# A change to a kernel

A Trainium2 kernel in Tile. Each change is traced through the code before it is run; then its result is given, and at the end why.

## The inputs

From the reference program:

~~~python
D_MODEL = 1024
BATCH = 1
SEQ = 1024
DEPTH = 1
DEC_BATCH = 8
DEC_SEQ = 16
PAST_LEN = 512
CHUNK = 64
Q_BLOCK = 128
A_HEADS = 4
A_QK_DIM = 64
A_V_DIM = 128
A_WIDTH = A_HEADS * A_V_DIM
R_HEADS = 4
R_K_DIM = 128
R_V_DIM = 128
R_WIDTH = R_HEADS * R_V_DIM
D_FF = 2816
CONV_W = 3
N_BUCKETS = 32
MAX_DISTANCE = 128
ROPE_BASE = 10000.0
EPS = 1e-6
NEG_INF = -1e30
kernel_name = 'hymba_diffattn_retnet_convffn_adaln_step'
_first_inputs = setup_inputs
_narrow_inputs = setup_inputs
~~~

The reference program's inputs, by name, type and shape:

~~~text
x_prompt: float32 [1, 1024, 1024]
x_sample: float32 [8, 16, 1024]
cache_k: float32 [1, 8, 512, 4, 128]
cache_v: float32 [1, 8, 512, 4, 128]
state_ret: float32 [1, 8, 4, 128, 128]
state_conv: float32 [1, 8, 2, 5632]
c_prompt: float32 [1, 1024]
c_sample: float32 [8, 1024]
w_ada: float32 [1, 1024, 6144]
b_ada: float32 [1, 6144]
g_mix: float32 [1, 1024]
w_in: float32 [1, 1024, 3584]
lambda_q1: float32 [1, 64]
lambda_k1: float32 [1, 64]
lambda_q2: float32 [1, 64]
lambda_k2: float32 [1, 64]
g_sub_a: float32 [1, 128]
g_sub_r: float32 [1, 128]
w_out: float32 [1, 1024, 1024]
g_ffn: float32 [1, 1024]
w_up: float32 [1, 1024, 5632]
w_conv: float32 [1, 3, 5632]
b_conv: float32 [1, 5632]
w_down: float32 [1, 2816, 1024]
rel_bias: float32 [32, 4]
g_final: float32 [1024]
~~~

## The kernel

This version passes the check below. Parts that the changes do not touch are left out, as marked.

~~~python
from contextlib import ExitStack
import concourse.bass as bass
import concourse.tile as tile
from concourse import mybir
from concourse._compat import with_exitstack
F32 = mybir.dt.float32
F32R = mybir.dt.float32r
BF16 = mybir.dt.bfloat16
ACTF = mybir.ActivationFunctionType
ALU = mybir.AluOpType
AX = mybir.AxisListType
PSUM = bass.MemoryType.PSUM
D = 1024
SEQ = 1024
NB = 8
TD = 16
PAST = 512
NT = 9
NTOK = 1152
NH = 4
DFF = 2816
NFT = DFF // 128
# ... lines 23 to 26 left out
UW = 2 + SEQ + NB * (TD + 2)
YW = UW - 2
C_ID, C_J, C_J16, C_SELD, C_SEL, C_HALF, C_SUM = 0, 128, 256, 384, 512, 768, 770
C_W = 802
R_DP, R_QP, R_KP, R_KE, R_KO, R_DS, R_QE, R_QO = 0, 512, 1024, 1028, 1032, 1036, 1548, 2060
R_P, R_W = 1036, 2572
QA, KA, VA, QR, KR, VR, GR = 0, 512, 1024, 1536, 2048, 2560, 3072
MARKS = []
@with_exitstack
def body(ctx: ExitStack, tc: tile.TileContext, i):
    nc = tc.nc
    mk = lambda l: MARKS.append((int(nc.get_next_instruction_name().split('-')[1]), l))
    V, S, G, T = nc.vector, nc.scalar, nc.gpsimd, nc.tensor
    gam = [1.0 - 2.0 ** (-5.0 - h) for h in range(NH)]
    def pool(name, bufs=1, **kw):
        return tc.tile_pool(name=name, bufs=bufs, **kw)
    def split(hi, lo, src):
        S.copy(hi, src)
        V.tensor_tensor(out=lo, in0=src, in1=hi.bitcast(F32), op=ALU.subtract)
    def mm3(out, sh, sl, mh, ml, first, last):
        T.matmul(out, lhsT=sh, rhs=mh, start=first, stop=False)
# ... lines 48 to 54 stand in the diff
    d_x1 = tc.dram_tile([NTOK, D], F32, name="d_x1")
    d_on = tc.dram_tile([NTOK, 512], F32, name="d_on")
    d_b = tc.dram_tile([NH, 384], F32, name="d_b")
    cst = ctx.enter_context(pool("cst"))
    ident_all = cst.tile([128, C_W], F32, name="ident_all")
    nc.sync.dma_start(ident_all, i["cpack"])
    ident = ident_all[:, C_ID:C_ID + 128]
    anti = ident_all[:, C_J:C_J + 128]
    anti16 = ident_all[:, C_J16:C_J16 + 128]
# ... lines 64 to 86 left out
    aux = wst.enter_context(pool("stg", side="right"))
    wp = wst.enter_context(pool("w", side="right"))
    def w4(shape, dt, name):
        return wp.tile(shape, dt, tag="w4", bufs=6, name=name)
    psd = ctx.enter_context(pool("psd", space=PSUM))
    def dn():
        return psd.tile([128, 512], F32, tag="dn", bufs=2, name="dn")
    def tp():
        return psd.tile([128, 4, 128], F32, tag="tp", bufs=2, name="tp")
# ... lines 96 to 100 left out
        V.tensor_scalar(out=r, in0=ss, scalar1=1.0 / dim, scalar2=EPS, op0=ALU.mult, op1=ALU.add)
        G.tensor_tensor(out=r, in0=r, in1=nhalf[:, 0:n], op=ALU.pow)
        return r
    def load_w(base, c, tiles=None):
        a, b = tiles or ([w4([128, 4, 256], F32R, "w") for _ in range(2)] for _ in range(2))
        if len(a) == 1:
            a, b = ([x_[0][:, 0:4], x_[0][:, 4:8]] for x_ in (a, b))
        for q in range(4):
            raw = wp.tile([128, 2, 256], F32, tag="raw", bufs=3, name="raw")
            nc.sync.dma_start(raw, w_in[q * 256:(q + 1) * 256, base + c:base + c + 256]
                              .rearrange("(k p) f -> p k f", p=128))
            sl = slice(q % 2 * 2, q % 2 * 2 + 2)
            split(a[q // 2][:, sl], b[q // 2][:, sl], raw)
        return [(a[k // 4][:, k % 4], b[k // 4][:, k % 4]) for k in range(8)]
    def load_wt(base, c):
        a, b = (w4([128, 8, 128], F32R, "w") for _ in range(2))
        for q in range(2):
            raw = wp.tile([128, 4, 128], F32, tag="raw", bufs=3, name="raw")
            nc.sync.dma_start(raw, w_in[q * 512:(q + 1) * 512, base + c:base + c + 128]
                              .rearrange("(k p) f -> p k f", p=128))
            split(a[:, 4 * q:4 * q + 4], b[:, 4 * q:4 * q + 4], raw)
        return a, b
    def with_extra(pl):
        def f():
            t_ = [pl.tile([128, 4, 256], F32R, tag="wx", bufs=2, name="w") for _ in range(2)]
# ... lines 126 to 141 stand in the diff
        if can() and units[0][2] is None:
            units[0][2] = units[0][0]()
    def later(ns, fn):
        pend.append((prog["now"] + ns, fn))
    def step():
        while pend and pend[0][0] <= prog["now"]:
# ... lines 148 to 169 left out
    def drain(done):
        while prog["done"] < done and (units or prog["cur"]):
            step()
        prog["bal"] = 0.0
    def drain_all():
        while units or prog["cur"]:
# ... lines 176 to 187 stand in the diff
            V.tensor_tensor(out=sg.rearrange("p (a d) -> p a d", d=64), in0=ps_.rearrange("p (a d) -> p a d", d=64),
                            in1=cs[:, 0].unsqueeze(1).to_broadcast([128, 4, 64]), op=ALU.mult)
            V.scalar_tensor_tensor(out=tm[:, :, 0], in0=pv[:, :, 1], scalar=-1.0, in1=sb, op0=ALU.mult, op1=ALU.mult)
            V.tensor_tensor(out=tm[:, :, 1], in0=pv[:, :, 0], in1=sb, op=ALU.mult)
            G.tensor_tensor(out=sg, in0=sg, in1=tm.rearrange("p h a d -> p (h a d)"), op=ALU.add)
        elif pfx == "gr":
            S.activation(out=sg, in_=ps_, func=ACTF.Silu)
        elif t % 2:
            S.copy(sg, ps_)
        else:
            V.tensor_copy(sg, ps_)
        nc.scalar.dma_start(d, sg)
    def dst_of(pfx, c):
        if pfx == "v":
            a, b = i["v_prompt"], i["v_sample"]
# ... lines 203 to 210 stand in the diff
        r = rstd_of(pl, ss, n, 128)
        V.tensor_tensor(out=src, in0=src, in1=r.unsqueeze(2).to_broadcast([128, n, 128]), op=ALU.mult)
    with ExitStack() as st:
        ps = st.enter_context(pool("ps0", space=PSUM))
        sp = st.enter_context(pool("start"))
        mk('start')
        c_sb = sp.tile([32, D], F32, tag="x", bufs=3, name="c_sb")
        V.memset(c_sb, 0.0)
        nc.sync.dma_start(c_sb[0:1], i["c_prompt"])
        nc.sync.dma_start(c_sb[1:9], i["c_sample"])
        S.activation(out=c_sb, in_=c_sb, func=ACTF.Silu)
        cT = sp.tile([128, 8, 32], F32, name="cT")
        pt = tp().rearrange("p a b -> p (a b)")[:, 0:256].rearrange("p (k r) -> p k r", k=8)
        for k in range(8):
            T.transpose(pt[:, k], c_sb[:, k * 128:(k + 1) * 128], ident[0:32, 0:32])
# ... lines 226 to 239 left out
        for src, n, dst in ((rows1, 106, cv1), (rows2, 88, cv2), (rows3, 48, cv3)):
# ... lines 241 to 246 left out
        for t in order:
            xt = sp.tile([128, D], F32, tag="x", bufs=3, name="xt")
            nc.sync.dma_start(xt, xrow(t))
            ss = sp.tile([128, 1], F32, tag="ss", bufs=3, name="ss")
            jk = sp.tile([128, D], BF16, tag="jk", bufs=1, name="jk")
# ... lines 252 to 262 left out
        def ada_third(th):
# ... lines 264 to 269 left out
            for k in range(8):
                w_ = []
                for q in range(2):
                    w_.append(sp.tile([128, 1024], F32, tag="wa", bufs=4, name="wa"))
                    c0 = th * 2048 + q * 1024
# ... lines 275 to 288 left out
        w0 = load_w(VA, 0)
        acc = [dn(), dn()] + [ps.tile([128, 512], F32, name=f"acc{a_}") for a_ in range(3)]
        def ada_k(kt):
            wa = []
            for s_ in range(2):
                if kt % 2:
                    w_ = w4([128, 8, 128], F32, "wa")
                else:
                    w_ = sp.tile([128, 8, 128], F32, tag="wa", bufs=4, name="wa")
                c0 = s_ * D + kt * 128
# ... lines 299 to 324 left out
        def acc_k(kt):
            for t in range(NT):
                ps_ = acc[t // 2][:, t % 2 * 256:t % 2 * 256 + 256]
                first = kt == 0 and t % 2 == 0
                T.matmul(ps_, lhsT=hs(hhi, kt, t), rhs=w0[kt][0], start=first, stop=False, skip_group_check=True)
                T.matmul(ps_, lhsT=hs(hhi, kt, t), rhs=w0[kt][1], start=False, stop=False, skip_group_check=True)
                T.matmul(ps_, lhsT=hs(hlo, kt, t), rhs=w0[kt][0], start=False, stop=(kt == 7), skip_group_check=True)
        for kt in range(8):
            ada_k(kt)
            if kt:
                acc_k(kt - 1)
        acc_k(7)
        for t in range(NT):
            evac("v", 0, t, acc[t // 2][:, t % 2 * 256:t % 2 * 256 + 256])
        mk('ada12')
        lv = sp.tile([128, 4, 64], F32, name="lv")
        for n_, nm in enumerate(("lambda_q1", "lambda_k1", "lambda_q2", "lambda_k2")):
            src = i[nm]
            nc.sync.dma_start(lv[:, n_], bass.AP(src.tensor, src.offset, [[0, 128], [1, 64]]))
        lp = sp.tile([128, 2, 64], F32, name="lp")
        V.tensor_tensor(out=lp, in0=lv[:, 0::2], in1=lv[:, 1::2], op=ALU.mult)
        ls = sp.tile([128, 2], F32, name="ls")
        V.tensor_reduce(out=ls, in_=lp, op=ALU.add, axis=AX.X)
        S.activation(out=ls, in_=ls, func=ACTF.Exp)
        V.tensor_tensor(out=nlam, in0=ls[:, 1:2], in1=ls[:, 0:1], op=ALU.subtract)
# ... lines 350 to 356 stand in the diff
        pb = ps.tile([128, 512], F32, tag="pa", bufs=1, name="pb")
        T.matmul(pb[0:NH, 0:384], lhsT=rb, rhs=oh, start=True, stop=True)
        bv = sp.tile([NH, 384], F32, name="bv")
        V.tensor_copy(bv, pb[0:NH, 0:384])
        nc.sync.dma_start(d_b, bv)
        pv = ada_third(1)
        put(mB[1], pv, 2)
        pv = ada_third(2)
        put(mA[1], pv, 0)
        scale1(mA[1], g_ffn)
        mk('A0')
        wx = with_extra(sp)
        add_dense("v", VA, 256, wx)
        add_dense("vr", VR, 0)
        add_dense("vr", VR, 256, wx)
        add_dense("kr", KR, 0)
        drain_all()
    prog["done"] = 0
    man = ExitStack()
    man.enter_context(tc.manual_schedule(engines={mybir.EngineType.PE}))
    with ExitStack() as st:
# ... lines 378 to 382 left out
        def build_nb():
            for h in range(NH):
                hk = ap.tile([128, 256], F32, tag="t2", bufs=2, name="hk")
# ... lines 386 to 402 left out
        def dense_t(nm, h, w_):
# ... lines 404 to 408 left out
            L, H = slice(0, 64), slice(64, 128)
            for blk in range(3):
                n = 384 if blk < 2 else 256
                sl = slice(blk * 384, blk * 384 + n)
                pb = dn()
                for k in range(8):
                    mm3(pb[:, 0:384], a[:, k], b[:, k], hhi[:, k, blk * 384:blk * 384 + 384],
                        hlo[:, k, blk * 384:blk * 384 + 384], k == 0, k == 7)
                    yield 480
                if nm == "q":
                    qs = tl["qs"]
                    for x_, z_, hf in ((L, H, 0), (H, L, 1)):
                        S.activation(out=qs[x_, hf, sl], in_=pb[x_, 0:n], func=ACTF.Copy, scale=0.125)
# ... lines 422 to 430 stand in the diff
                khi, klo = tl["khi"], tl["klo"]
                for x_, z_, hf in ((L, H, 0), (H, L, 1)):
                    S.copy(khi[x_, hf, sl], pb[x_, 0:n])
                    V.tensor_tensor(out=klo[x_, hf, sl], in0=pb[x_, 0:n], in1=khi[x_, hf, sl].bitcast(F32),
                                    op=ALU.subtract)
                    G.tensor_copy(khi[z_, hf, sl], khi[x_, hf, sl])
# ... lines 437 to 482 left out
        def weighted(h, vt, qb, e, sm, pTs):
            if qb % 4 == 0:
                o4s[0] = ap.tile([128, 4, 128], F32, tag="o4", bufs=2, name="o4")
            o4 = o4s[0]
# ... lines 487 to 493 left out
        def heads_out(h, qb, o4):
            p_ = tp()
            for n in range(4):
                T.transpose(p_[:, n], o4[:, n], ident)
            om = ap.tile([128, 512], F32, tag="t2", bufs=2, name="om")
            S.activation(out=om, in_=p_.rearrange("p a b -> p (a b)"), func=ACTF.Copy, scale=g_sa)
            nc.sync.dma_start(d_m[h, :, qb // 4 * 512:qb // 4 * 512 + 512], om)
        F1, F3 = 1000, 800
        mk('qk')
        for h in range(NH):
            add_t("k", KA, h)
            add_t("q", QA, h)
        def spare():
            return [[ap.tile([128, 8, 256], F32R, tag=z_, bufs=2, name="w")] for z_ in ("khi", "klo")]
# ... lines 508 to 510 left out
        drain(2)
        vt = load_v(0)
        cur = (0, vt, 0) + scores(0, kqs[0], 0)
        for n_ in range(8 * NH):
            h, qb = divmod(n_, 8)
            mk('attn%d' % h)
            nxt = None
            if n_ < 8 * NH - 1:
                h2, qb2 = divmod(n_ + 1, 8)
                if qb2 == 0:
# ... lines 521 to 533 stand in the diff
        mk('dec')
# ... lines 535 to 553 stand in the diff
            kcs[b] = dp.tile([128, 4, 512], F32, tag="kc", bufs=2, name="kc")
            nc.sync.dma_start(kcs[b], i["cache_k"][b].rearrange("(n p) f -> p n f", p=128))
        def load_vc(b):
            vc = dp.tile([128, 4, 512], F32, tag="vc", bufs=2, name="vc")
            vn = dp.tile([TD, 512], F32, tag="vn", bufs=1, name="vn")
# ... lines 559 to 575 left out
        def dscore(b, KT):
            s_ = pva.tile([128, 1024], F32, tag="sc", bufs=2, name="sc")
            for (c0, c1) in ((0, 512), (512, 528)):
                for h in range(NH):
                    T.matmul(s_[32 * h:32 * h + 32, c0:c1], lhsT=qbd[:, h, b].rearrange("p a t -> p (a t)"),
                             rhs=KT[:, h, c0:c1], start=True, stop=True, skip_group_check=True)
            sm = dp.tile([128, 4], F32, tag="sm", bufs=3, name="sm")
            nk = PAST + TD
            V.tensor_tensor(out=s_[:, 384:nk], in0=s_[:, 384:nk], in1=nbs, op=ALU.add)
            V.tensor_reduce(out=sm[:, 0:1], in_=s_[:, 0:nk], op=ALU.max, axis=AX.X, negate=True)
# ... lines 586 to 592 stand in the diff
            pT = dp.tile([128, 5, 128], F32, tag="pT", bufs=2, name="pT")
            p_ = tp()
            for n in range(4):
                T.matmul(p_[:, n], lhsT=e[:, n * 128:n * 128 + 128], rhs=dm, start=True, stop=True)
            S.copy(pT[:, 0:4], p_)
# ... lines 598 to 601 left out
        def dout(b, pT):
            if b % 4 == 0:
                o4s[0] = dp.tile([128, 4, 128], F32, tag="o4", bufs=1, name="o4")
            o4 = o4s[0]
            vc, vn = vcs.pop(b)
            po = tp().rearrange("p a b -> p (a b)")
            for n in range(5):
                for h in range(NH):
                    lt = pT[:, n, 32 * h:32 * h + 32] if n < 4 else pT[0:TD, 4, 32 * h:32 * h + 32]
                    rt = vc[:, n, h * 128:h * 128 + 128] if n < 4 else vn[:, h * 128:h * 128 + 128]
                    T.matmul(po[32 * h:32 * h + 32, 0:128], lhsT=lt, rhs=rt, start=(n == 0), stop=(n == 4),
# ... lines 613 to 619 stand in the diff
            for n in range(4):
                T.transpose(p_[:, n], o4[:, n], ident)
            for n in range(4):
                S.activation(out=om[:, :, b - 3 + n],
# ... lines 624 to 636 stand in the diff
            if b < NB:
                if b + 1 < NB:
# ... lines 639 to 650 left out
        while pend:
            fill(500)
        drain(10)
        nc.sync.dma_start(d_m[0:4, :, SEQ:NTOK].rearrange("h p c -> p h c"), om.rearrange("p h b t -> p h (b t)"))
# ... lines 655 to 676 stand in the diff
        G.tensor_tensor(out=on, in0=on, in1=sg, op=ALU.mult)
        return raw, on
    def pro2(raw, on):
        p_ = tp()
        for h in range(NH):
            T.transpose(p_[:, h], on[:, h * 128:(h + 1) * 128], ident)
        S.activation(out=raw[:, 4:8], in_=p_, func=ACTF.Copy, scale=g_sr)
        mh = c1.tile([128, 8, 128], F32R, tag="mh", bufs=2, name="mh")
        ml = c1.tile([128, 8, 128], F32R, tag="ml", bufs=2, name="ml")
        split(mh, ml, raw)
        return mh, ml
    with ExitStack() as st:
        mk('ret')
        rp = st.enter_context(pool("ret"))
        pr_ = st.enter_context(pool("psr", space=PSUM))
        def rt():
            return pr_.tile([128, 4, 128], F32, tag="r", bufs=4, name="rt")
        rc = rp.tile([128, R_P], F32, name="rc")
        nc.sync.dma_start(rc, i["rpack"][:, 0:R_P])
        stt = rp.tile([128, NH, 128], F32, name="state")
# ... lines 697 to 703 stand in the diff
        lds = {}
        def load_t(t):
            rows = slice(t * 128, (t + 1) * 128)
            ld = {}
            for n_ in ("qr", "kr", "vr"):
                ld[n_] = rp.tile([128, NH, 128], F32, tag="ld" + n_, bufs=2, name="ld")
                nc.sync.dma_start(ld[n_].rearrange("p h d -> p (h d)"), d_r[n_][rows])
            lds[t] = ld["qr"], ld["kr"], ld["vr"]
        def rflip(t):
            q, k, v = lds[t]
            pq = rt()
            for h in range(NH):
                T.transpose(pq[:, h], q[:, h], ident)
            QT = rp.tile([128, NH, 128], F32, tag="QT", bufs=2, name="QT")
            S.copy(QT, pq)
# ... lines 719 to 725 stand in the diff
                T.transpose(pk[:, h], k[:, h], ident)
            KT = rp.tile([128, NH, 128], F32, tag="KT", bufs=2, name="KT")
            S.copy(KT, pk)
            kd = []
            for off in ((R_KP,) if t < 8 else (R_KE, R_KO)):
                x_ = rp.tile([128, NH, 128], F32, tag="QT" if kd else "Kd", bufs=2, name="Kd")
                G.tensor_tensor(out=x_, in0=k, in1=rc[:, off:off + 4].unsqueeze(2).to_broadcast([128, NH, 128]),
                                op=ALU.mult)
                kd.append(x_)
            return QT, KT, qd, kd
        def rscore(t, QT, KT):
            pS = rt()
# ... lines 738 to 744 stand in the diff
            q, k, v = lds.pop(t)
            po = rt().rearrange("p a b -> p (a b)")
            if t < 8:
                for h in range(NH):
                    T.matmul(po[:, h * 128:h * 128 + 128], lhsT=AT[:, h], rhs=v[:, h], start=True, stop=(t == 0))
# ... lines 750 to 785 left out
            os_ = rp.tile([128, NH, 128], F32, tag="os", bufs=2, name="os")
            ss = rp.tile([128, NH], F32, tag="ss", bufs=2, name="ss")
# ... lines 788 to 790 left out
            r = rstd_of(rp, ss, NH, 128)
            V.tensor_tensor(out=os_, in0=pv, in1=r.unsqueeze(2).to_broadcast([128, NH, 128]), op=ALU.mult)
            nc.sync.dma_start(d_on[rows], os_.rearrange("p h e -> p (h e)"))
        sbs = {}
        def load_s(b):
# ... lines 796 to 806 stand in the diff
        for n in range(NT + 1):
            t = seq[n] if n < NT else None
            if n < NT:
                QT, KT, qd, kd = rflip(t)
            fill(RF)
            if last:
                rout(*last)
# ... lines 814 to 823 stand in the diff
            if n < NT:
                last = (t, rscore(t, QT, KT), qd, kd)
            if n == 8:
                ms[0] = pro2(*px)
                px = pro(1)
            fill(RF)
# ... lines 830 to 851 stand in the diff
            p_ = dn()
            for k in range(8):
                mm3(p_, mh[:, k], ml[:, k], woh[hf][:, k], wol[hf][:, k], k == 0, k == 7)
            sl = slice(hf * 512, hf * 512 + 512)
            tm = c1.tile([128, 512], F32, tag="tm", bufs=2, name="tm")
            V.tensor_tensor(out=tm, in0=p_, in1=gt[:, sl], op=ALU.mult)
            G.tensor_tensor(out=xt[:, sl], in0=xt[:, sl], in1=tm, op=ALU.add)
            if hf:
                nc.sync.dma_start(d_x1[t * 128:(t + 1) * 128], xt)
        def tail(t, xt):
            ss = c2.tile([128, 1], F32, tag="ss", bufs=2, name="ss")
            xn = c2.tile([128, D], F32, tag="xn", bufs=1, name="xn")
            S.activation(out=xn, in_=xt, func=ACTF.Square, accum_out=ss)
            r = rstd_of(c2, ss, 1, D)
            V.tensor_scalar_mul(xn, xt, r)
            hf_ = c2.tile([128, 8, 128], F32, tag="hfc", bufs=1, name="hfc")
            A, B = mA[1], mB[1]
            for q in range(2):
                p_ = ct()
                for k in range(4):
                    T.transpose(p_[:, k], xn[:, (4 * q + k) * 128:(4 * q + k + 1) * 128], ident)
                for k in range(4):
                    kk = 4 * q + k
                    if t < 8:
                        V.tensor_scalar(out=hf_[:, kk], in0=p_[:, k], scalar1=A[:, kk, 0:1], scalar2=B[:, kk, 0:1],
                                        op0=ALU.mult, op1=ALU.add)
                    else:
                        hv = hf_[:, kk].rearrange("p (b t) -> p b t", t=TD)
                        V.tensor_tensor(out=hv, in0=p_[:, k].rearrange("p (b t) -> p b t", t=TD),
                                        in1=A[:, kk, 1:9].unsqueeze(2).to_broadcast([128, NB, TD]), op=ALU.mult)
                        V.tensor_tensor(out=hv, in0=hv,
                                        in1=B[:, kk, 1:9].unsqueeze(2).to_broadcast([128, NB, TD]), op=ALU.add)
# ... lines 884 to 936 stand in the diff
            for s in range(2):
                U = fp.tile([128, UW], F32, tag="U", bufs=2, name="U")
                G.memset(U[:, 0:2], 0.0)
                us = U[:, U0:].rearrange("p (b c) -> p b c", c=TD + 2)
                G.tensor_copy(us[:, :, 0:2], scT.rearrange("p (b j) k -> p b j k", j=2)[:, :, :, kts[s]])
# ... lines 942 to 948 stand in the diff
                if blk < 2:
                    S.copy(U[:, 2 + blk * 384:2 + blk * 384 + 384], pb[:, 0:384])
                else:
                    S.copy(U[:, 770:1026], pb[:, 0:256])
                    S.copy(U[:, U0:].rearrange("p (b c) -> p b c", c=TD + 2)[:, :, 2:],
# ... lines 954 to 976 left out
            def new_y():
                ys.append(fp.tile([128, UW], F32, tag="y", bufs=3, name="y"))
# ... lines 979 to 1003 left out
        def load_wd(ft):
            w_ = [w4([128, D], F32R, n_) for n_ in ("wgh", "wgl", "wdh", "wdl")]
            for hf in range(2):
                sl = slice(hf * 512, hf * 512 + 512)
                raw = wp.tile([128, 512], F32, tag="raw", bufs=3, name="raw")
# ... lines 1009 to 1018 left out
        def down(ft):
            gs, ws = [gated.pop(ft)], [load_wd(ft)]
            for t in range(NT):
                for hf in range(2):
                    sl = slice(hf * 512, hf * 512 + 512)
                    p_ = tp().rearrange("p a b -> p (a b)") if hf else dn()
                    down_mm(p_, t, sl, gs, ws)
                    if ft == 0 and t == 8:
                        S.copy(facc[:, t, sl], p_)
# ... lines 1028 to 1042 stand in the diff
        ws = [load_wd(NFT - 2), load_wd(NFT - 1)]
        gtp = gate_f(1)
        x1s = fp.tile([128, D], F32, tag="U", bufs=2, name="x1")
        nc.sync.dma_start(x1s, d_x1[SEQ:NTOK])
        for t in (8, 0, 1, 2, 3, 4, 5, 6, 7):
            f = facc[:, t]
# ... lines 1049 to 1055 stand in the diff
                V.tensor_tensor(out=f[:, sl], in0=f[:, sl], in1=p_, op=ALU.add)
                if t == 8:
                    V.tensor_tensor(out=f[:, sl], in0=f[:, sl], in1=gtp[:, sl], op=ALU.mult)
                    V.tensor_tensor(out=f[:, sl], in0=f[:, sl], in1=x1s[:, sl], op=ALU.add)
            ss = fp.tile([128, 1], F32, tag="ss", bufs=2, name="ss")
            tm = fp.tile([128, D], F32, tag="y", bufs=3, name="tm")
# ... lines 1062 to 1066 left out
        for n in range(7):
# ... lines 1068 to 1070 left out
            sr = fp.tile([128, 128], F32, tag="sr", bufs=1, name="sr")
# ... lines 1072 to 1081 left out
_SHAPES = {"x_prompt": (1024, 1024), "x_sample": (128, 1024), "cache_k": (8, 512, 512), "cache_v": (8, 512, 512),
# ... lines 1083 to 1087 left out
def _consts():
    import math
    import numpy as np
    f = np.float32
    n = np.arange(128)
# ... lines 1093 to 1099 stand in the diff
        if r == 0:
            cp[p, C_SEL:C_SEL + 128] = 1
        elif r <= NB:
            cp[p, C_SEL + 128 + (r - 1) * TD:C_SEL + 128 + r * TD] = 1
    cp[:, C_HALF] = (n // 16) % 2 == 0
    cp[:, C_HALF + 1] = (n // 16) % 2 == 1
    cp[n, C_SUM + n % 32] = 1
    rp = np.zeros((128, R_W), np.float64)
# ... lines 1108 to 1111 left out
    for h in range(NH):
        g = 1.0 - 2.0 ** (-5.0 - h)
        dec = np.where(ii >= jj, g ** np.maximum(ii - jj, 0), 0.0) * sc
# ... lines 1115 to 1128 left out
    rope = np.stack([co, si], 1).astype(f)
# ... lines 1130 to 1133 left out
    oh = (np.arange(32)[:, None] == bucket[None]).astype(f)
    oh[15] -= 1
    return {"cpack": cp, "rpack": rp.astype(f), "rope": rope, "onehot": oh}
def kernel(**inputs):
# ... lines 1138 to 1143 left out
    src = {n: _np.ascontiguousarray(inputs[n]).reshape(s) for n, s in _SHAPES.items()}
# ... lines 1145 to 1150 left out
    for n, _, s in _OUTS:
# ... lines 1152 to 1156 left out
~~~

## The check

Each version is built for the chip and then run in the instruction-level simulator with its race detector on. The run must end, and the outputs must be finite and agree with the reference within bounds. A version can fail by a data race, a semaphore race, a deadlock, NaN or inf, wrong values, a read of memory that it has not written, or a refusal by the build. The simulator fills memory that was never written with NaN and refuses most reads of bytes that still belong to an earlier tile. Tile gives a tile its slot at its first write; tiles of one tag take their slots in the order in which the code first writes them, while other ready work may be reordered; a deadlock over slots is found when the kernel is built.

## Change 1, to the kernel above

~~~diff
--- before.py
+++ after.py
@@ -48,7 +48,7 @@
         T.matmul(out, lhsT=sh, rhs=ml, start=False, stop=False)
         T.matmul(out, lhsT=sl, rhs=mh, start=False, stop=last)
     mk('cst')
-    d_qs = tc.dram_tile([NH, 128, 128], F32, name="d_qs")
+    d_qs = tc.dram_tile([128, NH, NB * 2 * TD], F32, name="d_qs")
     d_ks = tc.dram_tile([NH, 128, 128], F32, name="d_ks")
     d_r = {n: tc.dram_tile([NTOK, 512], F32, name="d_" + n) for n in ("qr", "kr", "vr", "gr")}
     d_m = tc.dram_tile([4, 128, NTOK], F32, name="d_m")
@@ -126,16 +126,16 @@
             u_ = [w4([128, 4, 256], F32R, "w") for _ in range(2)]
             return [t_[0], u_[0]], [t_[1], u_[1]]
         return f
-    def dense(pfx, base, c, w_):
+    def dense(pfx, base, c, w_, rope):
         for t in range(NT):
             ps_ = dn()
             for k in range(8):
                 mm3(ps_[:, 0:256], hs(hhi, k, t), hs(hlo, k, t), w_[k][0], w_[k][1], k == 0, k == 7)
                 yield 320
-            evac(pfx, c, t, ps_[:, 0:256])
-    units, pend, prog = [], [], {"cur": None, "bal": 0.0, "now": 0.0, "done": 0, "lim": 99}
+            evac(pfx, c, t, ps_[:, 0:256], rope)
+    units, pend, prog = [], [], {"cur": None, "bal": 0.0, "now": 0.0, "done": 0, "lim": 99, "rope": None}
     def add_dense(pfx, base, c, tiles=None):
-        units.append([lambda: load_w(base, c, tiles and tiles()), lambda w_: dense(pfx, base, c, w_), None])
+        units.append([lambda: load_w(base, c, tiles and tiles()), lambda w_: dense(pfx, base, c, w_, prog["rope"]), None])
     def can():
         return units and prog["done"] + (prog["cur"] is not None) < prog["lim"]
     def prefetch():
@@ -176,12 +176,15 @@
             step()
         while pend:
             pend.pop(0)[1]()
-    def evac(pfx, c, t, ps_):
+    def evac(pfx, c, t, ps_, rope=None):
         d = dst_of(pfx, c)(t)
         sg = aux.tile([128, 256], F32, tag="sg", bufs=3, name="sg")
         if pfx in ("qr", "kr"):
-            cs = aux.tile([128, 2, 64], F32, tag="cs", bufs=2, name="cs")
-            nc.sync.dma_start(cs, i["rope"][t * 128:(t + 1) * 128])
+            if rope is not None:
+                cs = rope[:, t]
+            else:
+                cs = aux.tile([128, 2, 64], F32, tag="cs", bufs=2, name="cs")
+                nc.sync.dma_start(cs, i["rope"][t * 128:(t + 1) * 128])
             tm = aux.tile([128, 2, 2, 64], F32, tag="rot", bufs=2, name="rot")
             pv = ps_.rearrange("p (h a d) -> p h a d", h=2, a=2)
             sb = cs[:, 1].unsqueeze(1).to_broadcast([128, 2, 64])
@@ -203,8 +206,8 @@
             return lambda t: (a[t * 128:(t + 1) * 128, c:c + 256] if t < 8 else b[:, c:c + 256])
         d = d_r[pfx]
         return lambda t: d[t * 128:(t + 1) * 128, c:c + 256]
-    def small_norm(pl, src, n):
-        sq = pl.tile([128, n, 128], F32, tag="t2", bufs=2, name="sq")
+    def small_norm(pl, src, n, bufs=2):
+        sq = pl.tile([128, n, 128], F32, tag="t2", bufs=bufs, name="sq")
         V.tensor_tensor(out=sq, in0=src, in1=src, op=ALU.mult)
         ss = pl.tile([128, n], F32, tag="ssn", bufs=2, name="ssn")
         V.tensor_reduce(out=ss, in_=sq, op=ALU.add, axis=AX.X)
@@ -350,7 +353,7 @@
         V.tensor_scalar_add(nlam, nlam, -LAM0)
         V.scalar_tensor_tensor(out=lamcol, in0=ident_all[:, C_HALF + 1:C_HALF + 2], scalar=nlam,
                                in1=ident_all[:, C_HALF:C_HALF + 1], op0=ALU.mult, op1=ALU.add)
-        oh = sp.tile([32, 384], F32, name="oh")
+        oh = sp.tile([128, 512], F32, tag="jk", bufs=1, name="oh")[0:32, 0:384]
         rb = sp.tile([32, NH], F32, name="rb")
         nc.sync.dma_start(oh, i["onehot"])
         nc.sync.dma_start(rb, i["rel_bias"])
@@ -422,9 +425,12 @@
                         V.scalar_tensor_tensor(out=qs[z_, hf, sl], in0=pb[x_, 0:n], scalar=0.125,
                                                in1=qs[x_, hf, sl].bitcast(F32), op0=ALU.mult, op1=ALU.subtract)
                     if blk == 2:
-                        st_ = aux.tile([128, 128], F32, tag="ss", bufs=1, name="st_")
-                        S.activation(out=st_, in_=pb[:, 256:384], func=ACTF.Copy, scale=0.125)
-                        nc.scalar.dma_start(d_qs[h], st_)
+                        st_ = aux.tile([128, NB, 2, TD], F32, tag="ss", bufs=1, name="st_")
+                        G.memset(st_, 0.0)
+                        for x_, hf in ((L, 0), (H, 1)):
+                            S.activation(out=st_[x_, :, hf], in_=pb[x_, 256:384].rearrange("p (b t) -> p b t", t=TD),
+                                         func=ACTF.Copy, scale=0.125)
+                        nc.scalar.dma_start(d_qs[:, h], st_.rearrange("p b a t -> p (b a t)"))
                     continue
                 kf = aux.tile([128, 3, 128], F32, tag="kf", bufs=1, name="kf")
                 S.copy(kf.rearrange("p a b -> p (a b)"), pb[:, 0:384])
@@ -521,13 +527,14 @@
                     drain(2 * h2 + 2)
                     vt = load_v(h2)
                 nxt = (h2, vt, qb2) + scores(h2, kqs[h2], qb2)
-            prog["lim"] = 2 * NH + 9 if n_ >= 22 else (n_ + 2) // 8 * 2 + 4
+            prog["lim"] = 2 * NH + 1 if n_ >= 22 else (n_ + 2) // 8 * 2 + 4
             fill(F1)
             pTs = flip(*cur)
             fill(1300)
             weighted(*cur, pTs)
             fill(F3)
             cur = nxt
+        prog["lim"] = 99
         while pend:
             fill(500)
     with ExitStack() as st:
@@ -535,19 +542,11 @@
         dp = st.enter_context(pool("dec"))
         pva = st.enter_context(pool("psb", space=PSUM))
         qbd = dp.tile([128, NH, NB, 2, TD], F32, name="qbd")
-        V.memset(qbd[0:64, :, :, 1], 0.0)
-        V.memset(qbd[64:128, :, :, 0], 0.0)
+        nc.sync.dma_start(qbd.rearrange("p h b a t -> p h (b a t)"), d_qs)
         knT = dp.tile([128, NH, 128], F32, name="knT")
-        for hf in range(2):
-            for h in range(NH):
-                nc.sync.dma_start(qbd[64 * hf:64 * hf + 64, h, :, hf],
-                                  d_qs[h, 64 * hf:64 * hf + 64].rearrange("p (b t) -> p b t", t=TD))
         nc.sync.dma_start(knT, d_ks.rearrange("h p c -> p h c"))
-        hk = dp.tile([128, 144], F32, name="hk")
-        for h in range(NH):
-            for hf in range(2):
-                nc.sync.dma_start(hk[h * 32 + hf * 16:h * 32 + hf * 16 + 16],
-                                  bass.AP(d_b.tensor, d_b.offset + h * 384 + 112, [[1, 16], [1, 144]]))
+        hk = dp.tile([64, 144], F32, name="hk")
+        nc.sync.dma_start(hk, bass.AP(d_b.tensor, d_b.offset + 112, [[384, NH], [1, 16], [1, 144]]))
         om = dp.tile([128, NH, NB, TD], F32, name="om")
         kcs, vcs = {}, {}
         def load_k(b):
@@ -586,7 +585,7 @@
             e = dp.tile([128, nk], F32, tag="e", bufs=2, name="e")
             S.activation(out=e, in_=s_[:, 0:nk], func=ACTF.Exp, bias=sm[:, 0:1], scale=1.0, accum_out=sm[:, 1:2])
             V.reciprocal(out=sm[:, 2:3], in_=sm[:, 1:2])
-            dm = dp.tile([128, 128], F32, tag="dm", bufs=2, name="dm")
+            dm = dp.tile([128, 128], F32, tag="dm", bufs=1, name="dm")
             V.tensor_scalar(out=dm, in0=seld, scalar1=sm[:, 2:3], scalar2=lamcol, op0=ALU.mult, op1=ALU.mult)
             return e, dm
         def dflip2(b, e, dm):
@@ -613,7 +612,7 @@
                              skip_group_check=True)
             V.tensor_copy(o4[:, b % 4], po[:, 0:128])
             if b % 4 == 3:
-                small_norm(dp, o4, 4)
+                small_norm(dp, o4, 4, 1)
                 later(4500, lambda: dec_out(b, o4))
         def dec_out(b, o4):
             p_ = tp()
@@ -624,13 +623,15 @@
                              in_=p_[:, n].rearrange("p (h z t) -> p h z t", h=NH, z=2)[:, :, 0],
                              func=ACTF.Copy, scale=g_sa)
         add_dense("qr", QR, 256, with_extra(dp))
-        DW, DF = 12000, 1000
+        DW, DF = 12000, 800
         add_dense("gr", GR, 0)
         load_k(0)
+        prog["rope"] = dp.tile([128, NT, 2, 64], F32, name="rope")
+        nc.sync.dma_start(prog["rope"], i["rope"].rearrange("(t p) a d -> p t a d", p=128))
         fill(DW)
         nbs = dp.tile([128, 144], F32, name="nbs")
         p_ = tp().rearrange("p a b -> p (a b)")
-        T.matmul(p_[:, 0:144], lhsT=anti16, rhs=hk, start=True, stop=True)
+        T.matmul(p_[:, 0:144], lhsT=anti16[0:64], rhs=hk, start=True, stop=True)
         V.tensor_copy(nbs, p_[:, 0:144])
         last = None
         for b in range(NB + 1):
@@ -655,22 +656,39 @@
     wo_st = ExitStack()
     ca = wo_st.enter_context(pool("ca"))
     woh, wol = [], []
-    def load_wo(pl, hf, rl, nraw):
+    def load_wo(pl, hf, stage, n):
         a = pl.tile([128, 8, 512], F32R, name=f"woh{hf}")
         b = pl.tile([128, 8, 512], F32R, name=f"wol{hf}")
-        for k in range(8):
-            raw = rl.tile([128, 512], F32, tag="raw", bufs=nraw, name="raw")
-            nc.sync.dma_start(raw, i["w_out"][k * 128:(k + 1) * 128, hf * 512:hf * 512 + 512])
-            split(a[:, k], b[:, k], raw)
+        for k in range(0, 8, n):
+            raw = stage(k)
+            nc.sync.dma_start(raw, i["w_out"][k * 128:(k + n) * 128, hf * 512:hf * 512 + 512]
+                              .rearrange("(k p) f -> p k f", p=128))
+            split(a[:, k:k + n], b[:, k:k + n], raw)
         woh.append(a)
         wol.append(b)
     c1_st = ExitStack()
     c1 = None
+    w_up = i["w_up"]
+    def up_w(ft, ss=(0, 1), rl=None):
+        whl = []
+        for s in ss:
+            if s:
+                a, b = (w4([128, 8, 128], F32R, "up") for _ in range(2))
+            else:
+                a, b = (w0.tile([128, 8, 128], F32R, tag="u0", bufs=2, name="up") for _ in range(2))
+            c0 = s * DFF + ft * 128
+            for q in range(2):
+                raw = rl() if rl else wp.tile([128, 4, 128], F32, tag="raw", bufs=3, name="raw")
+                nc.sync.dma_start(raw, w_up[q * 512:(q + 1) * 512, c0:c0 + 128]
+                                  .rearrange("(k p) f -> p k f", p=128))
+                split(a[:, 4 * q:4 * q + 4], b[:, 4 * q:4 * q + 4], raw)
+            whl.append((a, b))
+        return whl
     def pro(t):
         rows = slice(t * 128, (t + 1) * 128)
         raw = c1.tile([128, 8, 128], F32, tag="mraw", bufs=1, name="mraw")
         nc.sync.dma_start(raw[:, 0:4], d_m[:, :, rows].rearrange("k p c -> p k c"))
-        on = c1.tile([128, 512], F32, tag="on", bufs=2, name="on")
+        on = c1.tile([128, 512], F32, tag="on", bufs=1, name="on")
         nc.sync.dma_start(on, d_on[rows])
         sg = c1.tile([128, 512], F32, tag="sgr", bufs=1, name="sgr")
         nc.sync.dma_start(sg, d_r["gr"][rows])
@@ -697,7 +715,7 @@
         def c4(off):
             if off < R_P:
                 return rc[:, off:off + 512].rearrange("p (h c) -> p h c", h=NH)
-            c_ = rp.tile([128, NH, 128], F32, tag={R_DS: "os", R_QE: "ldqr", R_QO: "ldkr"}[off], bufs=2, name="c4")
+            c_ = rp.tile([128, NH, 128], F32, tag="Qd" if off == R_QO else "os", bufs=2, name="c4")
             nc.sync.dma_start(c_.rearrange("p h c -> p (h c)"), i["rpack"][:, off:off + 512])
             return c_
         add_dense("gr", GR, 256, with_extra(rp))
@@ -719,7 +737,7 @@
             qd = []
             for off in ((R_QP,) if t < 8 else (R_QE, R_QO)):
                 x_ = rp.tile([128, NH, 128], F32, tag="KT" if qd else "Qd", bufs=2, name="Qd")
-                V.tensor_tensor(out=x_, in0=pq, in1=c4(off), op=ALU.mult)
+                V.tensor_tensor(out=x_, in0=pq, in1=c8[off] if t == 8 else c4(off), op=ALU.mult)
                 qd.append(x_)
             pk = rt()
             for h in range(NH):
@@ -738,7 +756,7 @@
             for h in range(NH):
                 T.matmul(pS[:, h], lhsT=KT[:, h], rhs=QT[:, h], start=True, stop=True)
             AT = rp.tile([128, NH, 128], F32, tag="AT", bufs=1, name="AT")
-            V.tensor_tensor(out=AT, in0=pS, in1=c4(R_DP if t < 8 else R_DS), op=ALU.mult)
+            V.tensor_tensor(out=AT, in0=pS, in1=c4(R_DP) if t < 8 else c8[R_DS], op=ALU.mult)
             return AT
         def rout(t, AT, qd, kd):
             rows = slice(t * 128, (t + 1) * 128)
@@ -796,11 +814,12 @@
             sbs[b] = rp.tile([128, NH, 128], F32, tag="sb", bufs=3, name="sb")
             nc.sync.dma_start(sbs[b], i["state_ret"][b].rearrange("h p e -> p h e"))
         ms = {}
-        RW, RF, RS = 8000, 1300, 1500
+        RW, RF, RS = 10000, 1300, 1400
         seq = [8] + list(range(8))
+        load_t(8)
+        c8 = {off: c4(off) for off in (R_QO, R_QE, R_DS)}
         for b in range(3):
             load_s(b)
-        load_t(8)
         load_t(0)
         fill(RW)
         last = None
@@ -814,10 +833,12 @@
                 if n + 1 < NT:
                     load_t(seq[n + 1])
             if n == 2:
-                load_wo(ca, 0, wp, 3)
-            if n == 7:
+                load_wo(ca, 0, lambda k: wp.tile([128, 1, 512], F32, tag="raw", bufs=3, name="raw"), 1)
+            if n == 6:
                 drain_all()
                 wst.close()
+                w0 = ctx.enter_context(pool("w0", side="right"))
+                scT = w0.tile([128, 16, 44], F32, name="scT")
                 c1 = c1_st.enter_context(pool("c1", side="right"))
                 px = pro(0)
             fill(RF)
@@ -830,22 +851,36 @@
     with ExitStack() as st:
         c2 = cp = st.enter_context(pool("cb"))
         mk('C')
+        load_wo(cp, 1, lambda k: cp.tile([128, 2, 512], F32, tag="xn" if k % 4 else "hfc", bufs=1, name="raw"), 2)
         ms[1] = pro2(*px)
-        load_wo(cp, 1, cp, 2)
-        man.close()
-        psc = st.enter_context(pool("psc", space=PSUM))
+        px = pro(2)
+        psc = ctx.enter_context(pool("psc", space=PSUM))
         def ct():
-            return psc.tile([128, 4, 128], F32, tag="ct", bufs=4, name="ct")
+            return psc.tile([128, 4, 128], F32, tag="up", bufs=4, name="ct")
         def gate(w_):
             g_ = cp.tile([128, D], F32, tag="gtm", bufs=1, name="gtm")
             for j in range(2):
-                p_ = dn()
+                p_ = ct().rearrange("p a b -> p (a b)")
                 T.matmul(p_, lhsT=ident_all[32 * j:32 * j + 32, C_SEL + 128 * w_:C_SEL + 128 * w_ + 128],
                          rhs=ada_sb[1][32 * j:32 * j + 32], start=True, stop=True)
                 S.copy(g_[:, j * 512:j * 512 + 512], p_)
             return g_
+        def flip_states():
+            srows = i["state_conv"].rearrange("a (r p) -> (a r) p", p=128)
+            sr = c1.tile([128, 8, 128], F32, tag="mraw", bufs=1, name="sr")
+            nc.sync.dma_start(sr[:, 0:5], srows[0:640].rearrange("(n r) p -> r n p", r=128))
+            nc.sync.dma_start(sr[0:64, 5], srows[640:704])
+            scf = scT.rearrange("p a b -> p (a b)")
+            for n in range(0, 6, 4):
+                p_ = tp()
+                e_ = min(4, 6 - n)
+                for m in range(e_):
+                    z = 64 if n + m == 5 else 128
+                    T.transpose(p_[:, m, 0:z], sr[0:z, n + m], ident[0:z, 0:z])
+                z = min(704 - n * 128, 512)
+                V.tensor_copy(scf[:, n * 128:n * 128 + z], p_.rearrange("p a b -> p (a b)")[:, 0:z])
         def load_x(t):
-            xt = c1.tile([128, D], F32, tag="x", bufs=2, name="xt")
+            xt = c2.tile([128, D], F32, tag="x", bufs=2, name="xt")
             nc.sync.dma_start(xt, xrow(t))
             return xt
         def main(t, mh, ml, gt, xt, hf):
@@ -884,53 +919,37 @@
             split(hst(hhi, t), hst(hlo, t), hf_)
         gt = gate(0)
         xs = {t: load_x(t) for t in range(2)}
-        for t, hf in ((0, 0), (1, 0), (0, 1), (1, 1)):
+        for t, hf in ((0, 0), (1, 0), (0, 1)):
             main(t, *ms[t], gt, xs[t], hf)
-        for t in range(2, NT + 2):
-            if t < NT:
-                if t == 8:
-                    gt = gate(1)
-                ms[t] = pro2(*pro(t))
-                xt = load_x(t)
-            tail(t - 2, xs.pop(t - 2))
-            if t < NT:
-                for hf in range(2):
-                    main(t, *ms[t], gt, xt, hf)
-                xs[t] = xt
+        for t in range(1, NT):
+            if t > 1:
+                main(t, *ms[t], gt, xs[t], 0)
+            if t + 1 < NT:
+                ms[t + 1] = pro2(*px)
+                if t + 2 < NT:
+                    px = pro(t + 2)
+            main(t, *ms[t], gt, xs[t], 1)
+            if t == 3:
+                flip_states()
+            if t == 4:
+                w_first = up_w(0, (0,), lambda: c1.tile([128, 4, 128], F32, tag="tm", bufs=2, name="raw"))
+            if t + 1 == 8:
+                gt = gate(1)
+            tail(t - 1, xs.pop(t - 1))
+            if t + 1 < NT:
+                xs[t + 1] = load_x(t + 1)
+        c1_st.close()
+        wp = ctx.enter_context(pool("w2", side="right"))
+        w_first += up_w(0, (1,))
+        man.close()
+        tail(NT - 1, xs.pop(NT - 1))
     wo_st.close()
-    c1_st.close()
-    wp = ctx.enter_context(pool("w2", side="right"))
     with ExitStack() as st:
         mk('D')
         fp = st.enter_context(pool("f"))
-        pu_ = st.enter_context(pool("psu", space=PSUM))
         facc = fp.tile([128, NT, D], F32, name="facc")
         tails = fp.tile([128, 18, 44], F32, name="tails")
-        scT = fp.tile([128, 16, 44], F32, name="scT")
-        scf = scT.rearrange("p a b -> p (a b)")
-        srows = i["state_conv"].rearrange("a (r p) -> (a r) p", p=128)
-        for n in range(6):
-            m = min(128, 704 - n * 128)
-            sr = fp.tile([128, 128], F32, tag="sr", bufs=1, name="sr")
-            nc.sync.dma_start(sr[0:m], srows[n * 128:n * 128 + m])
-            p_ = tp()
-            T.transpose(p_[:, 0, 0:m], sr[0:m], ident[0:m, 0:m])
-            V.tensor_copy(scf[:, n * 128:n * 128 + m], p_[:, 0, 0:m])
-        w_up = i["w_up"]
         gated = {}
-        def up_w(ft):
-            whl = []
-            for s in range(2):
-                a = w4([128, 8, 128], F32R, "uph")
-                b = w4([128, 8, 128], F32R, "upl")
-                c0 = s * DFF + ft * 128
-                for q in range(2):
-                    raw = wp.tile([128, 4, 128], F32, tag="raw", bufs=3, name="raw")
-                    nc.sync.dma_start(raw, w_up[q * 512:(q + 1) * 512, c0:c0 + 128]
-                                      .rearrange("(k p) f -> p k f", p=128))
-                    split(a[:, 4 * q:4 * q + 4], b[:, 4 * q:4 * q + 4], raw)
-                whl.append((a, b))
-            return whl
         def up(ft, whl, by_block=False):
             kts = [s * NFT + ft for s in range(2)]
             Us, ys = [], []
@@ -942,7 +961,7 @@
                 Us.append(U)
             def mms(s, blk):
                 U, (a, b) = Us[s], whl[s]
-                pb = pu_.tile([128, 512], F32, tag="up", bufs=4, name="pb")
+                pb = dn() if kts == [0, NFT] and s == 0 and blk < 2 else psc.tile([128, 512], F32, tag="up", bufs=4, name="pb")
                 for k in range(8):
                     mm3(pb[:, 0:384], a[:, k], b[:, k], hhi[:, k, blk * 384:blk * 384 + 384],
                         hlo[:, k, blk * 384:blk * 384 + 384], k == 0, k == 7)
@@ -1028,15 +1047,17 @@
                     else:
                         V.tensor_tensor(out=facc[:, t, sl], in0=facc[:, t, sl], in1=p_, op=ALU.add)
         gtp = gate_f(0)
+        whl = w_first
         for ft in range(NFT - 1):
-            up(ft, up_w(ft))
+            up(ft, whl)
+            whl = up_w(ft + 1)
             if ft == 0:
                 for t in range(8):
                     nc.sync.dma_start(facc[:, t], d_x1[t * 128:(t + 1) * 128])
             else:
                 down(ft - 1)
         mk('end')
-        up(NFT - 1, up_w(NFT - 1), True)
+        up(NFT - 1, whl, True)
         gfin = fp.tile([128, D], F32, tag="U", bufs=2, name="gfin")
         nc.sync.dma_start(gfin, bass.AP(i["g_final"].tensor, i["g_final"].offset, [[0, 128], [1, D]]))
         gs = [gated.pop(NFT - 2), gated.pop(NFT - 1)]
@@ -1049,7 +1070,7 @@
             for hf in range(2):
                 sl = slice(hf * 512, hf * 512 + 512)
                 if hf:
-                    p_ = pu_.tile([128, 512], F32, tag="up", bufs=4, name="pf")
+                    p_ = psc.tile([128, 512], F32, tag="up", bufs=4, name="pf")
                 else:
                     p_ = dn()
                 down_mm(p_, t, sl, gs, ws)
@@ -1093,7 +1114,9 @@
     cp = np.zeros((128, C_W), f)
     cp[n, C_ID + n] = 1
     cp[n, C_J + 127 - n] = 1
-    cp[n, C_J16 + (n // 16) * 16 + 15 - n % 16] = 1
+    for z in (0, 16):
+        m = n[:64]
+        cp[m, C_J16 + (m // 16) * 32 + z + 15 - m % 16] = 1
     cp[n, C_SELD + (n // 32) * 32 + n % 16] = 1
     for p in range(128):
         r = p % 32
~~~

### Trace

1. Hunks in order, alterations only.
 - `d_qs` becomes [128, 4, 256].
 - `dense`/`evac` take `rope`; `prog` gains "rope".
 - `small_norm` takes `bufs`.
 - `oh` moves to tag `jk`.
 - `st_` becomes [128, 8, 2, 16], zeroed, two half-partition activations.
 - `lim` is 2*NH+1, then 99.
 - `qbd` is loaded by one DMA; `hk` is [64,144] by one DMA.
 - `dm` bufs=1; `t2` bufs=1 in dec.
 - `DF` 800; the `rope` tile is in `dp`; `anti16[0:64]` is the stationary operand.
 - `load_wo` takes a stage function; `up_w` moves up with tag `u0` in pool `w0`; `on` bufs=1.
 - The decay constants go into `c8`, on tags `Qd` and `os`; `load_t(8)` moves up.
 - `wst.close()` is at n == 6; `w0` and `scT` are opened there.
 - Phase C: staging on `hfc`/`xn`, `px = pro(2)`, `psc` on `ctx`, `ct` on tag `up`, new `flip_states` on tag `mraw`, `x` in `c2`, a new loop, and `man.close()` near its end.
 - Phase D: states and `psu` removed, `whl` fetched one unit ahead, first blocks in `dn()`.
 - `_consts`: new C_J16 pattern.

2. `d_qs` and `qbd`. `st_[L, :, 0]` and `st_[H, :, 1]` are written after `G.memset(st_, 0.0)`. Flattened, a row is (b a t), and `qbd` is viewed as "p h (b a t)", so zeros land at `[0:64, ..., 1]` and `[64:128, ..., 0]`, where the removed memsets put them. `st_` is SBUF, so the GpSimd memset is legal. All 256 columns of each head are written.

3. `hk` and anti16. Row 16h+i of `hk` holds d_b[h*384+112+i+c]. The constant has ones at column 32h+z+15-i for z = 0 and 16, so output row 32h+z+15-i takes hk row 16h+i. For h=1, i=3: row 19 goes to outputs 44 and 60. The old pattern sent its rows 35 and 51 (both i=3, h=1) to 32+12=44 and 48+12=60. The values agree. The source AP has dims 4, 16, 144 against a [64,144] tile: 9216 elements on both sides, with equal element order. Whether the builder wants equal ranks is not shown, so nothing is rested on it.

4. `oh` on tag `jk`: 512 fp32 is 2048 bytes, and the BF16 `jk` of 1024 elements is 2048 bytes. The earlier `jk` uses all precede it in the code. Partitions 0:32 by 0:384 are filled by the onehot DMA before the matmul.

5. `rope`. `dense(..., prog["rope"])` is evaluated when the unit's generator starts. `cs = rope[:, t]` is [128,2,64], as before. The tile lives in `dp`; could a qr/kr unit outlive it? `drain(10)` closes the printed phase but only steps until ten units are done, so it need not cover the `qr` unit added here; the units added afterwards are `gr`, which never touch `cs`. The unit list at lines 508 to 510 is left out.

6. `c8`. `R_QO` takes a `Qd` slot; `R_QE` and `R_DS` take both `os` slots. At t=8 the first `x_` takes the second `Qd` slot reading `c8[R_QE]`, and the second `x_` (tag `KT`) reads `c8[R_QO]`. `rscore` reads `c8[R_DS]`. `rout(8)`, which needs an `os` slot, is called at n=1, after all three reads. The next `Qd` write is in `rflip(0)`, after them too. No cycle.

7. The n == 6 point. Rows of tile 0 are stored by `rout(0)` at n=2, and `drain_all()` precedes `wst.close()`, so `pro(0)` finds `d_on` and the `gr` rows written. The name `w0` is rebound from the weight list to a pool; its old reader `acc_k` finished long before.

8. PSUM in C: `psd` has `dn` 2 and `tp` 2 banks, `psc` 4 under tag `up`; `psr` closed with its stack. That is 8 banks.

9. `load_wo(cp, 1, ...)`: k=0,4 use `hfc`, k=2,6 use `xn`, each 2*512*4 = 4096 bytes, equal to the `xn` and `hfc` tiles of `tail`. Each is consumed by its own `split` before the next stage of the tag, and `tail` comes later.

10. `mh`/`ml` with bufs=2. At t=1, `ms[2]` takes the slot of `ms[0]`, whose last reader `main(0, ..., 1)` ran before the loop. At t=2, `ms[3]` takes that of `ms[1]`, last read by `main(1, ..., 1)`. At t=7 `ms[8]` takes `ms[6]`'s. These close.

11. `mraw` with bufs=1. Before the loop, `ms[1] = pro2(*px)` ends the tile of `pro(1)`, then `px = pro(2)` takes the slot. At t=1 `pro2` ends pro(2)'s tile and `pro(3)` takes it. At t=2: pro(3) ends, `pro(4)` starts. At t=3: `ms[4] = pro2(*px)` ends pro(4)'s tile, and `px = pro(5)` writes the slot with `nc.sync.dma_start(raw[:, 0:4], ...)`. This tile stays in `px`.

12. Still at t=3, after `main(3, ..., 1)`, comes `flip_states()`: `sr = c1.tile([128, 8, 128], F32, tag="mraw", bufs=1, name="sr")`. Can `sr` get the one slot? Tiles of a tag are first written in code order, so it comes after pro(5)'s `raw`, which is freed only after its last accessors. Those are `S.activation(out=raw[:, 4:8], in_=p_, ...)` and `split(mh, ml, raw)` in the `pro2(*px)` of t=4.

13. Could t=4's `pro2` run ahead of `flip_states`? Its activation needs `T.transpose(p_[:, h], on[...], ident)` on the PE. `man.enter_context(tc.manual_schedule(engines={mybir.EngineType.PE}))` is still open, since `man.close()` now stands after the loop, so PE work is held to its written order. The transposes `T.transpose(p_[:, m, 0:z], sr[0:z, n + m], ...)` stand before it and read `sr`. The cycle: `sr` DMA waits for the release of `raw`; the release waits for `split`; `split` waits for the t=4 transposes; those stand behind the `sr` transposes, which wait for the `sr` DMA. `main(4, ..., 0)` also lies between and is stuck likewise.

14. Remaining places. `w_first` at t == 4 stages on tag `tm` with bufs=2, whose earlier tiles end inside `main`; `u0` has two slots for two tiles. `c1_st.close()` precedes `w2`; `up_w(0, (1,))` uses the new `wp`. In `flip_states`, n=4 gives z = 704-512 = 192, covering one whole block and 64 columns, all written. In D, fetching `whl` ahead of `down(ft - 1)` takes 2 `w4` tiles per set in code order.

15. Ranking. The possible rank complaint about `hk` is not supported by anything shown. The `mraw` cycle at t=3 holds on every schedule, because the tag has one slot and the PE order is fixed. The forecast is a deadlock over slots, found when the kernel is built.

Verdict before the run: it deadlocks (chance of passing: 4 in 100).

### Result

The version deadlocked.

~~~text
DeadlockException: Deadlock detected!
Tile xt_7990 (needed by I-7991, InstDMACopy from kernel.py::884) is waiting for a slot of tag 'x' of pool 'cb' (bufs=2); all of that tag's slots are held by xt_7759, xt_7876.
Tile on_7918 (needed by I-7919, InstDMACopy from kernel.py::692) is waiting for a slot of tag 'on' (without tag= or offset=, a tile's tag is its name) of pool 'c1' (bufs=1); all of that tag's slots are held by on_7801.
Tile sr_7835 (needed by I-7836, InstDMACopy from kernel.py::871) is waiting for a slot of tag 'mraw' of pool 'c1' (bufs=1); all of that tag's slots are held by mraw_7799.
Tile sgr_8034 (needed by I-8035, InstDMACopy from kernel.py::694) is waiting for a slot of tag 'sgr' (without tag= or offset=, a tile's tag is its name) of pool 'c1' (bufs=1); all of that tag's slots are held by sgr_7920.
Tile xn_7963 (needed by I-7964, InstActivation from kernel.py::899) is waiting for a slot of tag 'xn' (without tag= or offset=, a tile's tag is its name) of pool 'cb' (bufs=1); all of that tag's slots are held by xn_7849.
If the tiles on a line above must be live at the same time, raise bufs= for their tag or give some of them another tag.
  line 1176, in kernel: with _tile.TileContext(nc, schedule_with_timeline_sim=True) as tc:
~~~

## Trying a fix

Steps 11 to 13 found this fault. In pool `c1`, `sr_7835` waits for the one `mraw` slot, held by `mraw_7799`, the tile of `pro(5)`. A repair must flip the states between `pro2(*px)` and `pro(t + 2)`, where that slot is free, without needing another buffer.

~~~diff
--- before.py
+++ after.py
@@ -927,9 +927,9 @@
             if t + 1 < NT:
                 ms[t + 1] = pro2(*px)
+                if t == 3:
+                    flip_states()
                 if t + 2 < NT:
                     px = pro(t + 2)
             main(t, *ms[t], gt, xs[t], 1)
-            if t == 3:
-                flip_states()
             if t == 4:
                 w_first = up_w(0, (0,), lambda: c1.tile([128, 4, 128], F32, tag="tm", bufs=2, name="raw"))
~~~

The `mraw` tiles now follow as `pro(4)`, `sr`, `pro(5)`. The first ends at the `split` of the preceding `pro2`, and `sr` ends at its own transposes, which depend on nothing later on the PE. The waits on `on`, `sgr`, `xn` and `x` should dissolve with it. No tile or byte is added. The remaining risk is a later fault in phase D or in the left-out lines that the deadlock hid. Chance of passing: 85 in 100.

The patched version passed the check.

The pass confirms that moving `flip_states()` ends the deadlock; the patched version was not run on a chip. The patch cures the fault for the check and keeps the change. On the PE the `sr` transposes now stand before `main(3, ..., 1)`, and the loads of `pro(5)` into `mraw` wait for them. Loading `sr` there but flipping it after `main(3, ..., 1)`, with `pro(5)` last, is another place. The "must" in the text before the patch is therefore too strong: the slot is also free after the last `pro2(*px)` at `t == 7`, where no `pro(t + 2)` follows.

## Why change 1 failed

Two rules decide the case: tiles of one tag are first written in code order, as the check states, and the PE keeps its written order under `manual_schedule`, which the code opens as `man`. Before the change, `sr` had its own tag in pool `f` and was flipped in phase D, after the loop, so it never shared a slot with a tile kept in `px`.

On a chip. The build stops while the instructions are being ordered, so no program exists and nothing reaches a chip.

On a chip. The build stops while the instructions are being ordered, so no program exists and nothing reaches a chip.

The trace in hindsight. The forecast of the trace was right, and steps 11 to 13 decided it. Step 4 on the earlier uses of `jk`, and step 5 on the unit list, rest partly on left-out lines. The rank of the source of `hk`, left open in step 3, is answered by the patched version: it keeps that DMA and passed the check.

To carry over. When a new tile borrows a single-slot tag inside a software-pipelined loop, list which prefetched tile holds the slot at that point. Then check that neither its last accessor nor anything that accessor waits for comes after the new tile's accessors, for example through data, through another slot or through the order of an engine kept in manual order. Here the last accessor is the `split`, which is not on the PE but waits for transposes that are.
